# Decoder step: RWKV time mixing, attention and convolutional FFN, prompt plus samples

A Trainium2 kernel in raw Bass, and a series of changes to it. Each change is traced through the code, then its result is given.

The kernel runs 1024 prompt tokens and eight sampled sequences of eight tokens, 1088 columns in all, through RWKV time mixing, attention and feed-forward parts. In `rwkv_core` the columns form 17 chunks of 64: chunks 0 to 15 are the prompt and chunk `SC` = 16 holds the samples. Each stage in `ORDER` fills three PSUM banks, `3 * (st % 2) + g`, from TensorE, and VectorE or ScalarE takes them into SBUF, while GpSimd prepares `AMc` and the masked sample operands. `full` counts filled banks and `outd` or `outa` counts taken ones, and `free` makes TensorE wait until the stage two places earlier has been taken from the same bank. Banks 6 and 7 carry the prompt state from chunk to chunk under `stp` and `std`.

## The inputs

The reference program's inputs, by name, type and shape:

~~~text
x_prompt: float32 [1, 1024, 1024]
x_sample: float32 [8, 8, 1024]
state_shift: float32 [1, 8, 1024]
state_wkv: float32 [1, 8, 16, 64, 64]
cache_kv_w128: float32 [1, 8, 128, 2, 8, 64]
cache_kv_w512: float32 [1, 8, 512, 2, 8, 64]
cache_kv_w2048: float32 [1, 8, 1024, 2, 8, 64]
state_conv: float32 [2, 8, 2, 5632]
norm_g: float32 [2, 4, 1024]
rw_mu: float32 [1, 6, 1024]
rw_wr: float32 [1, 1024, 1024]
rw_wk: float32 [1, 1024, 1024]
rw_wv: float32 [1, 1024, 1024]
rw_wo: float32 [1, 1024, 1024]
rw_w0: float32 [1, 1024]
rw_w1: float32 [1, 1024, 64]
rw_w2: float32 [1, 64, 1024]
rw_a0: float32 [1, 1024]
rw_a1: float32 [1, 1024, 64]
rw_a2: float32 [1, 64, 1024]
rw_g1: float32 [1, 1024, 160]
rw_g2: float32 [1, 160, 1024]
rw_kk: float32 [1, 1024]
rw_ka: float32 [1, 1024]
rw_rk: float32 [1, 16, 64]
rw_lnx_g: float32 [1, 1024]
rw_lnx_b: float32 [1, 1024]
at_wqkv: float32 [1, 1024, 4608]
at_wo: float32 [1, 512, 1024]
ff_wup: float32 [2, 1024, 5632]
ff_conv_w: float32 [2, 3, 5632]
ff_conv_b: float32 [2, 5632]
ff_wdown: float32 [2, 2816, 1024]
~~~

## The kernel

This version passes the check below. Parts that the changes do not touch are left out, as marked.

~~~python
from contextlib import ExitStack
import numpy as np
import concourse.bass as bass
from concourse import mybir
F32 = mybir.dt.float32
ACT = mybir.ActivationFunctionType
ALU = mybir.AluOpType
AX = mybir.AxisListType
D, SEQ, NB, NS = 1024, 1024, 8, 8
P = 128
KT = D // P
T = SEQ + NB * NS
DFF = 2816
FT = DFF // P
PAIRS, HD, C = D // 128, 64, 64
NCH = T // C
GROUPS3 = ((128, 1), (512, 4), (2048, 16))
AP_ = 4
EPS, GN_EPS = 1e-6, 64e-5
DEC = float(np.exp(-0.5))
SCALE = HD ** -0.5
NEG = -1e30
TB = [(0, 384), (384, 384), (768, 320)]
class Machine:
    def __init__(self, nc, ctx):
        self.nc = nc
        sb = lambda n, w: ctx.enter_context(nc.sbuf_tensor("sb_" + n, [P, w], F32))
# ... lines 28 to 36 left out
        self.ps = ctx.enter_context(nc.psum_tensor("ps", [P, 8, 512], F32))
        self.norm_sems = [ctx.enter_context(nc.semaphore(f"norm_{n}")) for n in (
# ... lines 39 to 42 left out
def tiles(region, start, count, width):
    return region[:, start:start + count * width].rearrange("p (n w) -> p n w", w=width)
def load_constants(m, a):
    nc = m.nc
    with ExitStack() as ctx:
        loaded = ctx.enter_context(nc.semaphore("const_loaded"))
        block = ctx.enter_context(nc.Block())
        @block.vector
        def _(dve):
            dve.memset(m.eps[:, 0:1], EPS)
            dve.memset(m.eps[:, 1:2], GN_EPS)
        @block.sync
        def _(sp):
            sp.dma_start(m.X, a["xT"]).then_inc(loaded, 16)
            sp.dma_start(m.ng[:, :], a["ng"]).then_inc(loaded, 16)
            sp.dma_start(m.ident[:, :], a["c_ident"]).then_inc(loaded, 16)
            sp.dma_start(m.ones[:, :], a["c_ones"]).then_inc(loaded, 16)
            sp.wait_ge(loaded, 64)
# ... lines 61 to 70 left out
        def _(sp):
            if reload is not None:
                sp.dma_start(m.X, reload).then_inc(xin, 16)
        @block.scalar
        def _(act):
            for k in range(KT):
                if k >= 2:
                    act.wait_ge(summed, KT * u + k - 1)
                act.activation(sq[:, k % 2, :], src[:, k, :], ACT.Square).then_inc(squared, 1)
            act.wait_ge(summed, KT * u + KT)
            for b, (t0, n) in enumerate(TB):
                act.activation(rs[:, 0, t0:t0 + n], m.ps[:, b, 0:n], ACT.Sqrt,
                               bias=m.eps[:, 0:1], scale=1.0 / D).then_inc(rooted, 1)
        @block.tensor
        def _(pe):
            for k in range(KT):
                pe.wait_ge(squared, KT * u + k + 1)
                for b, (t0, n) in enumerate(TB):
                    mm = pe.matmul(m.ps[:, b, 0:n], m.ones[:, :], sq[:, k % 2, t0:t0 + n],
                                   start=(k == 0), stop=(k == KT - 1))
                mm.then_inc(summed, 1)
        @block.vector
        def _(dve):
            for b, (t0, n) in enumerate(TB):
                dve.wait_ge(rooted, 3 * u + b + 1)
                dve.reciprocal(rs[:, 1, t0:t0 + n], rs[:, 0, t0:t0 + n]).then_inc(inverted, 1)
            dve.wait_ge(inverted, 3 * u + 3)
            for k in range(KT):
                g = m.ng[:, gain * KT + k:gain * KT + k + 1]
                dve.scalar_tensor_tensor(out=m.H[:, k, :], in0=src[:, k, :], scalar=g, in1=rs[:, 1, :],
                                         op0=ALU.mult, op1=ALU.mult).then_inc(scaled, 1)
        @block.gpsimd
        def _(pool):
            if add:
                if reload is not None:
                    pool.wait_ge(xin, 16)
                for k in range(KT):
                    pool.wait_ge(scaled, KT * u + k + 1)
                    pool.tensor_tensor(m.X[:, k, :], m.X[:, k, :], m.H[:, k, :], ALU.add)
def ffn(m, a, layer):
    nc = m.nc
    PADW = SEQ + 2 + NB * (NS + 2)
    with ExitStack() as ctx:
        sem = lambda n: ctx.enter_context(nc.semaphore(f"ff{layer}_{n}"))
# ... lines 115 to 131 left out
            def keep_rows(tile, s):
                sp.wait_ge(kept, tile * 2 + 2)
                for q in range(2):
                    sp.dma_start(a["o_conv"][layer, bass.ds(tile + q * FT, 1)].rearrange("a p c -> p (a c)"),
                                 last2[:, 2 * s + q, :]).then_inc(stored[s], 16)
# ... lines 137 to 164 left out
        def _(pe):
            with pe.Fori(0, FT // 2) as i:
                for s in range(2):
                    pe.wait_ge(wload[s], i * 48 + 48)
                    for q in range(2):
                        for b, (t0, n) in enumerate(TB):
                            u = 6 * s + 3 * q + b
                            pe.wait_ge(padded, i * 12 + u + 1)
# ... lines 173 to 178 left out
            with pe.Fori(0, KT // 2) as i:
                for s in range(2):
                    pe.wait_ge(wd[s], i * 16 + 16)
                    for b, (t0, n) in enumerate(TB):
                        pe.wait_ge(out, i * 6 + 3 * s + b + 1)
                        for k in range(FT):
# ... lines 185 to 188 left out
        def _(act):
# ... lines 190 to 194 left out
            with act.Fori(0, FT // 2) as i:
                for s in range(2):
                    act.wait_ge(wload[s], i * 48 + 48)
                    act.wait_ge(conv, i * 4 + 2 * s + 1)
                    for q in range(2):
                        row = hp[:, 2 * s + q, :]
                        act.activation(pview(row)[:, :, 0:2],
                                       vec[:, s, 8 + 16 * q:24 + 16 * q].rearrange("p (b s) -> p b s", b=NB), ACT.Copy)
                        for b, (t0, n) in enumerate(TB):
                            act.wait_ge(up, i * 12 + 6 * s + 3 * q + b + 1)
                            src = m.ps[:, 3 * q + b, 0:n]
                            if b < 2:
                                act.activation(row[:, 2 + t0:2 + t0 + n], src, ACT.Copy).then_inc(padded, 1)
                            else:
                                act.activation(row[:, 2 + t0:2 + SEQ], src[:, 0:SEQ - t0], ACT.Copy)
                                act.activation(pview(row)[:, :, 2:2 + NS],
# ... lines 211 to 215 left out
            with act.Fori(0, KT // 2) as i:
                for s in range(2):
                    for b, (t0, n) in enumerate(TB):
                        act.wait_ge(down, i * 6 + 3 * s + b + 1)
                        act.activation(m.H[:, bass.ds(i * 2 + s, 1), t0:t0 + n].rearrange("p a t -> p (a t)"),
# ... lines 221 to 250 left out
def dense(m, name, w, kt, rhs, out):
    nc = m.nc
    with ExitStack() as ctx:
        sem = lambda n: ctx.enter_context(nc.semaphore(f"{name}_{n}"))
# ... lines 255 to 259 left out
        def _(sp):
            for s in range(2):
                sp.dma_start(wt[s], w[s]).then_inc(wload[s], 16)
            with sp.Fori(1, KT // 2) as i:
                for s in range(2):
                    sp.wait_ge(product, i * 6 - 6 + 3 * s + 3)
                    sp.dma_start(wt[s], w[bass.ds(i * 2 + s, 1)].rearrange(
                        "a p k c -> p (a k) c")).then_inc(wload[s], 16)
        @block.tensor
        def _(pe):
            with pe.Fori(0, KT // 2) as i:
                for s in range(2):
                    pe.wait_ge(wload[s], i * 16 + 16)
                    for b, (t0, n) in enumerate(TB):
                        pe.wait_ge(copied, i * 6 + 3 * s + b + 1)
                        for k in range(kt):
                            mm = pe.matmul(m.ps[:, 3 * s + b, 0:n], wt[s][:, k, :], rhs[:, k, t0:t0 + n],
                                           start=(k == 0), stop=(k == kt - 1))
                        mm.then_inc(product, 1)
        @block.scalar
        def _(act):
            for _u in range(6):
                act.nop().then_inc(copied, 1)
            with act.Fori(0, KT // 2) as i:
                for s in range(2):
                    for b, (t0, n) in enumerate(TB):
                        act.wait_ge(product, i * 6 + 3 * s + b + 1)
                        act.activation(out[:, bass.ds(i * 2 + s, 1), t0:t0 + n].rearrange("p a t -> p (a t)"),
                                       m.ps[:, 3 * s + b, 0:n], ACT.Copy).then_inc(copied, 1)
def store_y(m, a):
    nc = m.nc
    with ExitStack() as ctx:
        stored = ctx.enter_context(nc.semaphore("y_stored"))
        block = ctx.enter_context(nc.Block())
        @block.sync
        def _(sp):
            sp.dma_start(a["o_y"], m.X).then_inc(stored, 16)
            sp.wait_ge(stored, 16)
def rwkv_inputs(m, a, scratch):
    nc = m.nc
    L1 = 64 + 64 + 160
    MIXES = (("w", 1), ("a", 4), ("g", 5), ("r", 0), ("k", 2), ("v", 3))
    NU = 3 * PAIRS
    with ExitStack() as ctx:
        sem = lambda n: ctx.enter_context(nc.semaphore(f"in_{n}"))
# ... lines 305 to 342 left out
        def _(pool):
            pool.tensor_copy(last, m.H[:, :, SEQ - 1:T:NS]).then_inc(kept, 1)
# ... lines 345 to 363 left out
        def _(pe):
            u = 0
            for j, cols in enumerate(((0, 64), (64, 128), (128, 256), (256, 288))):
                src = (0, 1, 0, 0)[j]
                lo = 64 if j == 1 else 0
                if j == 0:
                    pe.wait_ge(params, 48)
                for b, (t0, n) in enumerate(TB):
                    if j >= 2:
                        pe.wait_ge(copied, 3 * (j - 2) + b + 1)
# ... lines 374 to 380 left out
            for j in range(3):
                with pe.Fori(0, PAIRS // 2) as i:
                    for s in range(2):
                        pe.wait_ge(wload[s], i * 16 + (16 + 64 * j))
                        pe.wait_ge(mixed, 32 + 8 * j)
                        for b, (t0, n) in enumerate(TB):
                            pe.wait_ge(copied, i * 6 + (24 * j + 3 * s + 6 + b + 1))
                            for k in range(KT):
                                mm = pe.matmul(m.ps[:, 3 * s + b, 0:n], wt[s][:, k, :],
                                               mix[(j + 1) % 2][:, k, t0:t0 + n],
                                               start=(k == 0), stop=(k == KT - 1))
                            mm.then_inc(product, 1)
        @block.scalar
        def _(act):
            for j, (tile, lo, rows, func) in enumerate(((0, 0, 64, ACT.Tanh), (0, 64, 64, ACT.Copy),
                                                        (1, 0, 128, ACT.Sigmoid), (2, 0, 32, ACT.Sigmoid))):
                for b, (t0, n) in enumerate(TB):
                    act.wait_ge(product, 3 * j + b + 1)
                    act.activation(lora[lo:lo + rows, tile, t0:t0 + n], m.ps[lo:lo + rows, 3 * (j % 2) + b, 0:n],
                                   func).then_inc(copied, 1)
            with act.Fori(0, NU // 2) as i:
                for s in range(2):
                    for b, (t0, n) in enumerate(TB):
                        act.wait_ge(product, i * 6 + (12 + 3 * s + b + 1))
                        act.activation(stage[:, s, t0:t0 + n], m.ps[:, 3 * s + b, 0:n], ACT.Copy).then_inc(copied, 1)
def rwkv_core(m, a, scratch):
    nc = m.nc
    G3 = [(0, 8), (8, 16), (16, NCH)]
    PC = NCH - 1
    SC = NCH - 1
    with ExitStack() as ctx:
        sem = lambda n: ctx.enter_context(nc.semaphore(f"rw_{n}"))
        consts, zeroed, loaded, prep_d, prep_a, bdin, copies, full, outd, outa, am, stp, std, masked, out_s, done = (
            sem(n) for n in ("consts", "zeroed", "loaded", "prep_d", "prep_a", "bdin", "copies", "psum_full", "dve_out",
                             "act_out", "level_mask", "state_psum", "state", "batch_masked",
                             "state_out", "pair_done"))
        row = lambda reg, n: reg[:, n * T:(n + 1) * T]
        ch = lambda t: t.rearrange("p (c s) -> p c s", s=C)
        V, G, RKR, Rt, Qt, Kk = (row(m.big, 10 + n) for n in range(6))
        SG, A, LS = (row(m.big, 19 + n) for n in range(3))
        EP, EI, Xs, Ts = (row(m.w, n) for n in range(4))
        lora = tiles(m.big, 16 * T, 3, T)
        offs = {"tmp": 0}
        def small(w):
            o = offs["tmp"]
            offs["tmp"] += w
            assert offs["tmp"] <= 5216
            return m.tmp[:, o:o + w]
        reset = small(T)
        lm = small(6 * C).rearrange("p (l j) -> p l j", l=6)
        ms = small(4 * C).rearrange("p (l j) -> p l j", l=4)
        two, bones = small(C), small(P)
        zeros, mean64 = m.w[:, 5 * T:5 * T + HD], m.w[:, 5 * T + HD:5 * T + HD + P]
        rowb = small(NB)
        lw2 = small(4 * P).rearrange("p (n j) -> p n j", n=4)
        pv = small(8)
        pend = small(PC + NB)
        qm = small(NB * (C + NS))
        sout = small(9 * HD).rearrange("p (n v) -> p n v", n=9)
# ... lines 440 to 451 left out
        def bank(st, g, lo=0, hi=P, c0=0, c1=None):
            n = G3[g][1] - G3[g][0] if c1 is None else c1
            return m.ps[lo:hi, 3 * (st % 2) + g, c0 * C:n * C].rearrange("p (c s) -> p c s", s=C)
        TAKER = {"sig": "a", "a": "a", "g": "a", "kn": "d", "at": "d", "kq": "d", "rb": "d", "rk": "d", "bt": "a",
                 "kt": "a", "vt": "a", "qt": "a", "bv": "a", "t0": "d"}
# ... lines 457 to 462 left out
        ORDER = list(TAKER)
        NST = len(ORDER)
# ... lines 465 to 467 left out
        def taken(st, g):
            who = TAKER[st]
            return 3 * sum(TAKER[x] == who for x in ORDER[:idx[st]]) + g + 1
        def wait_full(eng, i, st, g):
            eng.wait_ge(full, i * (3 * NST) + (3 * idx[st] + g + 1))
        def wait_taken(eng, i, st, g):
            sem, count = (outd, i * nd + taken(st, g)) if TAKER[st] == "d" else (outa, i * na + taken(st, g))
            eng.wait_ge(sem, count)
        block = ctx.enter_context(nc.Block())
# ... lines 477 to 494 left out
        def _(pool):
# ... lines 496 to 499 left out
            for i in range(PAIRS):
                for l in range(6):
                    for g, (c0, c1) in enumerate(G3):
                        if l == 0:
                            wait_taken(pool, i, "at", g)
                            wait_full(pool, i, "bt", g)
                        else:
                            wait_full(pool, i, f"t{l - 1}", g)
                            if l == 1:
# ... lines 509 to 512 left out
                wait_full(pool, i, "Y", 2)
                pool.tensor_tensor(um, bc(Uc[:, SC, :], NB), rowb.unsqueeze(2).broadcast_to([P, NB, HD]), ALU.mult)
                pool.tensor_tensor(vm, bc(VTc[:, SC, :], NB), rowb.unsqueeze(2).broadcast_to([P, NB, HD]),
                                   ALU.mult).then_inc(masked, 1)
        @block.scalar
        def _(act):
            for i in range(PAIRS):
                act.wait_ge(loaded, i * 96 + 96)
                for st, dst, func, bias in (("sig", SG, ACT.Sigmoid, PW0), ("a", A, ACT.Sigmoid, PA0), ("g", G, ACT.Copy, None)):
                    for g, (t0, n) in enumerate(TB):
                        wait_full(act, i, st, g)
                        src = m.ps[:, 3 * (idx[st] % 2) + g, 0:n]
                        if bias is None:
                            act.activation(dst[:, t0:t0 + n], src, func).then_inc(outa, 1)
                        else:
                            act.activation(dst[:, t0:t0 + n], src, func, bias=col(bias)).then_inc(outa, 1)
                act.wait_ge(prep_d, i * 7 + 1)
                act.activation(EP, Qt, ACT.Square).then_inc(prep_a, 1)
                wait_taken(act, i, "kn", 2)
                act.activation(EI, EI, ACT.Sqrt).then_inc(prep_a, 1)
                act.wait_ge(prep_d, i * 7 + 4)
                act.activation(EP, LS, ACT.Exp, scale=-DEC).then_inc(prep_a, 1)
                act.activation(EI, LS, ACT.Exp, scale=DEC).then_inc(prep_a, 1)
                act.activation(SG, SG, ACT.Exp, scale=-DEC).then_inc(prep_a, 1)
                act.drain()
                act.activation(pend[:, 0:PC], EP[:, C - 1:SEQ:C], ACT.Copy)
                act.activation(pend[:, PC:PC + NB], EP[:, SEQ + NS - 1:T:NS], ACT.Copy).then_inc(prep_a, 1)
                act.wait_ge(prep_d, i * 7 + 7)
                dst = qm.rearrange("p (b x) -> p b x", x=C + NS)[:, :, 0:NS]
                act.activation(dst, Qt[:, SEQ:T].rearrange("p (b s) -> p b s", b=NB), ACT.Copy).then_inc(copies, 1)
                def out(st, dst, scale=1.0):
                    for g, (c0, c1) in enumerate(G3):
                        wait_full(act, i, st, g)
                        act.activation(dst[:, c0:c1, :], bank(idx[st], g), ACT.Copy, scale=scale).then_inc(outa, 1)
                out("bt", BTc)
                out("kt", KTc)
                out("vt", VTc)
                out("qt", QTc)
                out("bv", BVc)
                out("G", Gc, scale=-1.0)
                out("U", Uc, scale=-1.0)
                for g, (c0, c1) in enumerate(G3):
                    t0, n = c0 * C, (c1 - c0) * C
                    wait_full(act, i, "Y", g)
                    act.activation(YT[:, t0:t0 + n], m.ps[:, 3 * (idx["Y"] % 2) + g, 0:n], ACT.Copy).then_inc(outa, 1)
                wait_taken(act, i, "mean", 2)
                act.activation(SQ2, YC, ACT.Square).then_inc(prep_a, 1)
                for g, (t0, n) in enumerate(TB):
                    wait_full(act, i, "var", g)
                    act.activation(RS2[:, t0:t0 + n], m.ps[:, 3 * (idx["var"] % 2) + g, 0:n], ACT.Sqrt,
                                   bias=m.eps[:, 1:2]).then_inc(outa, 1)
        @block.vector
        def _(dve):
            dve.nop().then_inc(done, 1)
            dve.wait_ge(zeroed, 1)
            dve.wait_ge(consts, 8 * 16)
            for i in range(PAIRS):
                dve.wait_ge(loaded, i * 96 + 96)
                dve.tensor_scalar(Qt, Kk, col(PKK), None, ALU.mult).then_inc(prep_d, 1)
                wait_taken(dve, i, "sig", 2)
                dve.tensor_tensor_scan(LS, reset, SG, 0.0, ALU.mult, ALU.add)
                dve.drain()
                dve.tensor_tensor(SG, LS, SG, ALU.subtract).then_inc(prep_d, 1)
                wait_taken(dve, i, "a", 2)
                dve.tensor_scalar(Ts, A, -1.0, col(PKA), ALU.add, ALU.mult)
                dve.drain()
                dve.scalar_tensor_tensor(out=Kk, in0=Ts, scalar=1.0, in1=Kk, op0=ALU.add, op1=ALU.mult)
                dve.drain()
                dve.scalar_tensor_tensor(out=RKR, in0=Rt, scalar=col(PRK), in1=Kk, op0=ALU.mult,
                                         op1=ALU.mult).then_inc(prep_d, 1)
                for g, (t0, n) in enumerate(TB):
                    wait_full(dve, i, "kn", g)
                    dve.tensor_scalar(EI[:, t0:t0 + n], m.ps[:, 3 * (idx["kn"] % 2) + g, 0:n], 1e-24, None,
                                      ALU.max).then_inc(outd, 1)
                dve.wait_ge(prep_a, i * 7 + 2)
                dve.reciprocal(Xs, EI)
                dve.drain()
                dve.tensor_tensor(Qt, Qt, Xs, ALU.mult).then_inc(prep_d, 1)
                dve.wait_ge(prep_d, i * 7 + 4)
                dve.tensor_tensor(A, A, Qt, ALU.mult).then_inc(prep_d, 1)
                dve.wait_ge(prep_a, i * 7 + 6)
                dve.wait_ge(prep_d, i * 7 + 5)
                dve.tensor_tensor(Rt, Rt, EP, ALU.mult).then_inc(prep_d, 1)
                dve.tensor_tensor(Qt, Qt, SG, ALU.mult).then_inc(prep_d, 1)
                dve.tensor_tensor(Bc, ch(A), ch(EI), ALU.mult)
                dve.tensor_tensor(Kc, ch(Kk), ch(EI), ALU.mult).then_inc(bdin, 1)
                def split(g):
                    c0, c1 = G3[g]
                    return [(c0, c1, int(g == 2))]
                for st, which, dst in (("at", 0, ATc), ("kq", 0, KQc), ("rb", 1, RBc), ("rk", 1, RKc)):
                    for g, (c0, c1) in enumerate(G3):
                        wait_full(dve, i, st, g)
                        for s0, s1, sampled in split(g):
                            mask = ms[:, which + 2 * sampled, :]
                            ins = dve.tensor_tensor(dst[:, s0:s1, :], bank(idx[st], g, 0, P, s0 - c0, s1 - c0),
                                                    bc(mask, s1 - s0), ALU.mult)
                        ins.then_inc(outd, 1)
                for g, (c0, c1) in enumerate(G3):
                    dve.wait_ge(am, i * 18 + g + 1)
                    dve.tensor_tensor(Yc[:, c0:c1, :], bc(two, c1 - c0), AMc[:, c0:c1, :], ALU.subtract)
                    wait_full(dve, i, "t0", g)
                    dve.tensor_tensor(Xc[:, c0:c1, :], bc(two, c1 - c0), bank(idx["t0"], g), ALU.subtract).then_inc(outd, 1)
                for l in range(1, 6):
                    for g, (c0, c1) in enumerate(G3):
                        wait_full(dve, i, f"t{l}", g)
                        dve.tensor_copy(Tc[:, c0:c1, :], bank(idx[f"t{l}"], g)).then_inc(outd, 1)
                    for st, dst in ((f"x{l}", Xc), (f"y{l}", Yc)):
                        if st in idx:
                            for g, (c0, c1) in enumerate(G3):
                                wait_full(dve, i, st, g)
                                dve.tensor_tensor(dst[:, c0:c1, :], dst[:, c0:c1, :], bank(idx[st], g),
                                                  ALU.subtract).then_inc(outd, 1)
                for g, (c0, c1) in enumerate(G3):
                    wait_full(dve, i, "H", g)
                    dve.tensor_copy(Hc[:, c0:c1, :], bank(idx["H"], g)).then_inc(outd, 1)
                for g, (c0, c1) in enumerate(G3):
                    wait_full(dve, i, "E", g)
                    dve.tensor_tensor(Ec[:, c0:c1, :], bc(two, c1 - c0), bank(idx["E"], g), ALU.subtract).then_inc(outd, 1)
                for g, (c0, c1) in enumerate(G3):
                    wait_full(dve, i, "N", g)
                    dve.tensor_tensor(Nc[:, c0:c1, :], bank(idx["N"], g, 0, P, 0, c1 - c0),
                                      pend[:, c0:c1].unsqueeze(2).broadcast_to([P, c1 - c0, HD]), ALU.mult).then_inc(outd, 1)
                wait_taken(dve, i, "N", 2)
                dve.tensor_copy(Sc[:, 0, :], Nc[:, 0, :]).then_inc(std, 1)
                for c in range(1, PC):
                    dve.wait_ge(stp, i * 16 + c)
                    dst = Sc[:, c, :] if c < PC - 1 else sout[:, 8, :]
                    dve.scalar_tensor_tensor(out=dst, in0=m.ps[:, 6 + c % 2, 0:HD], scalar=pend[:, c:c + 1],
                                             in1=Nc[:, c, :], op0=ALU.mult, op1=ALU.add).then_inc(std, 1)
                for g, (c0, c1) in enumerate(G3):
                    wait_full(dve, i, "W", g)
                    dve.tensor_tensor(Wc[:, c0:c1, :], BVc[:, c0:c1, :], bank(idx["W"], g), ALU.add).then_inc(outd, 1)
                for g, (t0, n) in enumerate(TB):
                    wait_full(dve, i, "mean", g)
                    dve.tensor_tensor(YC[:, t0:t0 + n], YT[:, t0:t0 + n], m.ps[:, 3 * (idx["mean"] % 2) + g, 0:n],
                                      ALU.subtract).then_inc(outd, 1)
                dve.wait_ge(stp, i * 16 + 16)
                dve.tensor_tensor(sout[:, 0:NB, :], m.ps[:, 6, :].rearrange("p (b v) -> p b v", b=NB), sbc, ALU.add)
                dve.drain()
                dve.tensor_tensor(sout[:, 0:NB, :], sout[:, 0:NB, :],
                                  pend[:, PC:PC + NB].unsqueeze(2).broadcast_to([P, NB, HD]), ALU.mult).then_inc(std, 1)
                wait_taken(dve, i, "var", 2)
                dve.reciprocal(SQ2, RS2)
                dve.drain()
                dve.scalar_tensor_tensor(out=YC, in0=YC, scalar=col(PLG), in1=SQ2, op0=ALU.mult, op1=ALU.mult)
                for g, (t0, n) in enumerate(TB):
                    wait_full(dve, i, "bonus", g)
                    dve.tensor_tensor(BB[:, t0:t0 + n], V[:, t0:t0 + n], m.ps[:, 3 * (idx["bonus"] % 2) + g, 0:n],
# ... lines 661 to 667 left out
        def _(pe):
            pe.wait_ge(zeroed, 1)
            pe.wait_ge(consts, 8 * 16)
            for i in range(PAIRS):
                def free(st, g):
                    if idx[st] >= 2:
                        wait_taken(pe, i, ORDER[idx[st] - 2], g)
                def blocks(st, parts):
                    for g, (t0, n) in enumerate(TB):
                        free(st, g)
                        for q, (lhs, rhs) in enumerate(parts):
                            mm = pe.matmul(m.ps[:, 3 * (idx[st] % 2) + g, 0:n], lhs, rhs[:, t0:t0 + n],
                                           start=(q == 0), stop=(q == len(parts) - 1))
                        mm.then_inc(full, 1)
                def chunks(st, parts, before=None, last=NCH):
                    for g, (c0, c1) in enumerate(G3):
                        free(st, g)
                        if before is not None:
                            before(g)
                        for c in range(c0, min(c1, last)):
                            for q, (lhs, rhs) in enumerate(parts):
                                for r in heads:
                                    mm = pe.matmul(m.ps[r, 3 * (idx[st] % 2) + g, (c - c0) * C:(c - c0 + 1) * C], lhs[r, c, :],
                                                   rhs[r, c, :] if len(rhs.shape) == 3 else rhs[r],
                                                   start=(q == 0), stop=(q == len(parts) - 1))
                        mm.then_inc(full, 1)
# ... lines 694 to 710 left out
                for l in range(1, 6):
                    def ready_t(g):
                        pe.wait_ge(am, i * 18 + 3 * l + g + 1)
                        wait_taken(pe, i, f"x{l - 1}" if l > 1 else "t0", g)
                    chunks(f"t{l}", [(AMc, Xc)], ready_t)
                    def ready_x(g):
                        wait_taken(pe, i, f"t{l}", g)
# ... lines 718 to 724 left out
                wait_taken(pe, i, "E", 2)
                for c in range(1, PC):
                    pe.wait_ge(std, i * 17 + c)
                    for r in heads:
                        mm = pe.matmul(m.ps[r, 6 + c % 2, 0:HD], Ec[r, c, :], Sc[r, c - 1, :], start=True, stop=True)
                    mm.then_inc(stp, 1)
                pe.wait_ge(std, i * 17 + PC)
                pe.wait_ge(copies, i * 1 + 1)
                for g, (c0, c1) in enumerate(G3):
                    free("W", g)
                    for c in range(c0, c1):
                        for r in heads:
                            dst = m.ps[r, 3 * (idx["W"] % 2) + g, (c - c0) * C:(c - c0 + 1) * C]
                            if c == 0:
                                mm = pe.matmul(dst, Qch[r, 0, :], zeros[r], start=True, stop=True)
                            elif c < PC:
                                mm = pe.matmul(dst, Qch[r, c, :], Sc[r, c - 1, :], start=True, stop=True)
                            else:
                                for b in range(NB):
                                    mm = pe.matmul(dst, qm[r, b * C:(b + 1) * C], sbc[r, b, :], start=(b == 0), stop=(b == NB - 1))
                    mm.then_inc(full, 1)
                chunks("U", [(Yc, Wc)], lambda g: wait_taken(pe, i, "W", g))
                for g, (c0, c1) in enumerate(G3):
                    free("Y", g)
                    wait_taken(pe, i, "U", g)
                    for c in range(c0, c1):
                        sampled = c == SC
                        if sampled:
                            for r in heads:
# ... lines 754 to 757 left out
                        for q, (lhs, rhs) in enumerate(((Sc, Rch), (Uc, RBc), (VTc, RKc))):
                            if q == 0 and (sampled or c == 0):
                                continue
                            for r in heads:
                                mm = pe.matmul(m.ps[r, 3 * (idx["Y"] % 2) + g, (c - c0) * C:(c - c0 + 1) * C],
                                               lhs[r, c - 1 if q == 0 else c, :], rhs[r, c, :],
                                               start=(q == (c == 0)) and not sampled, stop=(q == 2), skip_group_check=sampled)
                    mm.then_inc(full, 1)
                for g, (t0, n) in enumerate(TB):
                    free("mean", g)
                    wait_taken(pe, i, "Y", g)
                    pe.matmul(m.ps[:, 3 * (idx["mean"] % 2) + g, 0:n], mean64, YT[:, t0:t0 + n], start=True, stop=True).then_inc(full, 1)
                pe.wait_ge(masked, i * 1 + 1)
                for q, (lhs, rhs) in enumerate(((BTc, um), (KTc, vm))):
                    for r in heads:
                        mm = pe.matmul(m.ps[r, 6, :], lhs[r, SC, :], rhs[r].rearrange("p b v -> p (b v)"), start=(q == 0), stop=(q == 1))
                mm.then_inc(stp, 1)
                pe.wait_ge(prep_a, i * 7 + 7)
                blocks("var", [(mean64, SQ2)])
                blocks("bonus", [(bones, RKR)])
AO_TILE = 13
def prompt_attention(m, a, scratch):
    nc = m.nc
    with ExitStack() as ctx:
        sem = lambda n: ctx.enter_context(nc.semaphore(f"pa_{n}"))
# ... lines 783 to 789 left out
        Q, K, V, R = bt(0), bt(1), bt(2), bt(3)
        NMZ = [tiles(m.big, (4 + 3 * g) * T, 3, T) for g in range(3)]
        AO = tiles(m.big, AO_TILE * T, AP_, T)
        Vt = m.big[:, 17 * T:17 * T + 8 * P].rearrange("p (n j) -> p n j", n=8)
        COS, SIN = bt(18), bt(19)
        SM = [m.big[:, (20 * T + s * 1024):(20 * T + s * 1024 + 512)].rearrange("p (h k) -> p h k", h=2) for s in range(2)]
        PT = [m.big[:, (20 * T + s * 1024 + 512):(20 * T + s * 1024 + 1024)].rearrange("p (h k q) -> p h k q", h=2, k=2)
# ... lines 797 to 803 left out
        def tok(ap, g, i):
            if g == 0:
                return ap[..., i * P:(i + 1) * P]
            if g == 1:
                lead = "p" if len(ap.shape) == 2 else "p c"
                return ap[..., 0:SEQ].rearrange(f"{lead} (n j r) -> {lead} n r j", n=2, r=4)[..., i // 4, i % 4, :]
            lead = "p" if len(ap.shape) == 2 else "p c"
            return ap[..., 0:SEQ].rearrange(f"{lead} (j r) -> {lead} r j", r=16)[..., 2 * i:2 * i + 2, :]
        def stationary(ap, g, i):
            if g < 2:
                return [(slice(0, P), tok(ap, g, i))]
            one = ap[:, 0:SEQ].rearrange("p (j r) -> p r j", r=16)
            return [(slice(64 * r, 64 * r + 64), one[:, 2 * i + r, :]) for r in range(2)]
        def before(g, i):
            return (i - 1 if g == 0 and i else i - 4 if g == 1 and i >= 4 else None)
        block = ctx.enter_context(nc.Block())
        @block.sync
# ... lines 821 to 839 left out
        def _(pe):
            pe.sem_inc(proj, 45)
            pe.wait_ge(consts, 64)
            with pe.Fori(0, AP_) as i:
                for g in range(3):
                    def product(s, base, dest):
                        pe.wait_ge(wl[3 * g + s], i * 16 + 16)
                        for b, (t0, n) in enumerate(TB):
                            if s == 2:
                                pe.wait_ge(ptd, i * 18 + 6 * g + b + 1)
                            for k in range(KT):
                                mm = pe.matmul(m.ps[:, base + b, 0:n], slots[3 * g + s][:, k, :], m.H[:, k, t0:t0 + n],
                                               start=(k == 0), stop=(k == KT - 1))
                            mm.then_inc(proj, 1)
                    def rotate(n_, src, base):
                        for b, (t0, n) in enumerate(TB):
                            pe.wait_ge(pta, i * 27 + 9 * g + 3 * n_ + b + 1)
                            pe.matmul(m.ps[:, base + b, 0:n], rot, src[:, t0:t0 + n], start=True, stop=True).then_inc(proj, 1)
                    if g:
                        pe.wait_ge(pt, i * 24 + 8 * g)
                    else:
                        pe.wait_ge(merged, i * 1 + 1)
                    product(0, 0, Q)
# ... lines 863 to 869 left out
                    for i8 in range(8):
                        for rows, lhs in stationary(V, g, i8):
                            dst = m.ps[rows, 6 + i8 // 4, (i8 % 4) * P:(i8 % 4 + 1) * P]
                            if g < 2:
                                mm = pe.transpose(dst, lhs, m.ident[:, :])
                            else:
                                mm = pe.matmul(dst, lhs, m.ident[:, :], start=True, stop=True)
                        if i8 % 4 == 3:
# ... lines 878 to 880 left out
                    def scores(n):
                        if n >= 2:
                            pe.wait_ge(biased, i * 24 + 8 * g + n - 1)
                        for h in range(2):
                            r = slice(64 * h, 64 * h + 64)
                            for q, kt in ((0, before(g, n)), (1, n)):
                                if kt is None:
                                    continue
                                lhs = tok(Q[r], g, n) if g < 2 else R[r, n * P:(n + 1) * P]
                                mm = pe.matmul(m.ps[:, 2 * (n % 2) + h, q * P:(q + 1) * P], lhs, tok(K[r], g, kt),
                                               start=True, stop=True)
                        mm.then_inc(sfull, 1)
                    def turn(n):
                        pe.wait_ge(expd, i * 24 + 8 * g + n + 1)
                        if n >= 2:
                            pe.wait_ge(pt, i * 24 + 8 * g + n - 1)
                        for h in range(2):
                            for q in range(2):
                                if q or before(g, n) is not None:
                                    mm = pe.transpose(m.ps[:, 4 + n % 2, (2 * h + q) * P:(2 * h + q + 1) * P],
                                                      SM[n % 2][:, h, q * P:(q + 1) * P], m.ident[:, :])
                        mm.then_inc(ptfull, 1)
# ... lines 903 to 938 left out
                    def exps(n):
                        act.wait_ge(maxed, i * 24 + 8 * g + n + 1)
                        lo = 0 if before(g, n) is not None else P
                        for h in range(2):
                            ins = act.activation(SM[n % 2][:, h, lo:2 * P], SM[n % 2][:, h, lo:2 * P], ACT.Exp,
                                                 bias=nm[:, n, h:h + 1], accum_out=zz[:, n, h:h + 1])
                        ins.then_inc(expd, 1)
                    def take(n):
                        act.wait_ge(ptfull, i * 24 + 8 * g + n + 1)
                        if n >= 2:
                            act.wait_ge(nfull, i * 24 + 8 * g + n - 1)
                        ps = m.ps[:, 4 + n % 2, :].rearrange("p (h k q) -> p h k q", h=2, k=2)
                        lo = 0 if before(g, n) is not None else 1
                        act.activation(PT[n % 2][:, :, lo:2, :], ps[:, :, lo:2, :], ACT.Copy).then_inc(pt, 1)
# ... lines 953 to 962 left out
        def _(dve):
            dve.wait_ge(consts, 64)
            dve.nop().then_inc(merged, 1)
            with dve.Fori(0, AP_) as i:
# ... lines 967 to 1002 left out
                N, M, Z = ([NMZ[g][:, c, 0:SEQ] for g in range(3)] for c in range(3))
# ... lines 1004 to 1026 left out
def sampled_attention(m, a, scratch):
    nc = m.nc
    NK, CW = 9, (320, 512, 512)
    ROUNDS = NB // 2
    with ExitStack() as ctx:
        sem = lambda n: ctx.enter_context(nc.semaphore(f"sa_{n}"))
# ... lines 1033 to 1037 left out
        AO = tiles(m.big, AO_TILE * T, AP_, T)
# ... lines 1039 to 1051 left out
        def _(sp):
            for n, t in enumerate((q12, k12, v12)):
                sp.dma_start(t.rearrange("p g c t -> p (g c) t"), scratch[n].rearrange("n p t -> p n t")).then_inc(qkv_in, 16)
            with sp.Fori(0, ROUNDS) as i:
                for b in range(2):
                    sp.wait_ge(sfull, i * 1 + 1)
                    sp.dma_start(kt[b], a["kT"][bass.ds(i * 2 + b, 1)].rearrange("a p n k -> p (a n) k")).then_inc(kin[b], 16)
                sp.wait_ge(biased, i * 3 + 3)
                sp.dma_start(mask, a["c_smask"][bass.ds(i, 1)].rearrange("a p k -> p (a k)")).then_inc(mk, 16)
                for b in range(2):
                    sp.wait_ge(ofull, i * 1 + 1)
                    sp.dma_start(vv[b], a["vc"][bass.ds(i * 2 + b, 1)].rearrange("a p n k -> p (a n) k")).then_inc(vin[b], 16)
        @block.gpsimd
        def _(pool):
            pool.memset(small(3840, 1536), 0.0).then_inc(zeroed, 1)
        @block.tensor
        def _(pe):
# ... lines 1069 to 1076 left out
            with pe.Fori(0, ROUNDS) as i:
# ... lines 1078 to 1099 left out
                for b in range(2):
                    pe.wait_ge(vin[b], i * 16 + 16)
                    for c in range(AP_):
                        for n in range(12):
# ... lines 1104 to 1107 left out
                            if b == 0 and c == 0 and n in (0, 4, 8):
                                pe.wait_ge(pt, i * 4 + (n // 4 + 1 if n < 8 else 4))
                            mm = pe.matmul(m.ps[:, 7, (4 * b + c) * 16:(4 * b + c + 1) * 16], lhs, rhs, start=(n == 0), stop=(n == 11))
                mm.then_inc(ofull, 1)
# ... lines 1112 to 1158 left out
def hybrid_step(nc, a):
    rkv = nc.dram_tensor("rkv_scratch", [3 * PAIRS, P, T], F32, kind="Internal").ap()
    qkv = nc.dram_tensor("qkv_scratch", [3, 3 * AP_, P, NB * NS], F32, kind="Internal").ap()
# ... lines 1162 to 1182 left out
def _tiled(w):
    k, n = w.shape
    return np.ascontiguousarray(w.reshape(k // P, P, n // P, P).transpose(2, 1, 0, 3))
def _channels(x):
    t, c = x.shape
    return np.ascontiguousarray(x.T.reshape(c // P, P, t).transpose(1, 0, 2))
def _constants():
# ... lines 1190 to 1210 left out
    c["c_reset"] = np.tile(r, (P, 1))
# ... lines 1212 to 1219 left out
    pos = np.concatenate([np.arange(SEQ), np.tile(SEQ + np.arange(NS), NB)]).astype(f)
# ... lines 1221 to 1245 left out
def _by_channel(v):
    return np.ascontiguousarray(np.moveaxis(v.reshape(*v.shape[:-1], -1, P), -1, 0).reshape(P, -1))
# ... lines 1248 to 1287 left out
def _ffn_arrays(inp):
    r = {}
    r["wup"] = np.stack([_tiled(w) for w in np.asarray(inp["ff_wup"])])
    r["wdown"] = np.stack([_tiled(w) for w in np.asarray(inp["ff_wdown"])])
    cw, cb, st = (np.asarray(inp[n]) for n in ("ff_conv_w", "ff_conv_b", "state_conv"))
    vec = np.zeros((2, FT, P, 40), np.float32)
    cc = np.concatenate([cw, cb[:, None]], 1).reshape(2, 4, 2, FT, P)
    vec[..., 0:8] = cc.transpose(0, 3, 4, 2, 1).reshape(2, FT, P, 8)
    st = st.reshape(2, NB, 2, 2, FT, P)
    vec[..., 8:40] = st.transpose(0, 4, 5, 3, 1, 2).reshape(2, FT, P, 32)
    r["ffv"] = vec
    return r
_OUTS = {"o_y": (P, KT, T), "o_shift": (P, KT, 1 + NB), "o_state": (PAIRS, P, 9, HD),
         "o_k": (3 * AP_, P, T), "o_v": (3 * AP_, P, T), "o_conv": (2, 2 * FT, P, 2 + 2 * NB)}
def kernel(**inputs):
# ... lines 1303 to 1309 left out
    aps = {n: nc.dram_tensor(n, list(v.shape), F32, kind="ExternalInput").ap() for n, v in arrays.items()}
    aps |= {n: nc.dram_tensor(n, list(s), F32, kind="ExternalOutput").ap() for n, s in _OUTS.items()}
# ... lines 1312 to 1325 left out
~~~

## The check

Each version is built for the chip and then run in the instruction-level simulator with its race detector on. The run must end, and the outputs must be finite and agree with the reference within bounds. A version can fail by a data race (a PSUM bank conflict among them), a semaphore race, a deadlock, NaN or inf, wrong values, a read of memory that it has not written, or a refusal by the build. The simulator fills memory that was never written with NaN and refuses most reads of bytes that still belong to an earlier tile.

## Change 1, to the kernel above

This one passes the check and is taken as given; some later changes start from it.

~~~diff
--- before.py
+++ after.py
@@ -405,7 +405,7 @@
                         act.activation(stage[:, s, t0:t0 + n], m.ps[:, 3 * s + b, 0:n], ACT.Copy).then_inc(copied, 1)
 def rwkv_core(m, a, scratch):
     nc = m.nc
-    G3 = [(0, 8), (8, 16), (16, NCH)]
+    G3 = [(0, 6), (6, 12), (12, NCH)]
     PC = NCH - 1
     SC = NCH - 1
     with ExitStack() as ctx:
@@ -598,7 +598,7 @@
                 dve.tensor_tensor(Kc, ch(Kk), ch(EI), ALU.mult).then_inc(bdin, 1)
                 def split(g):
                     c0, c1 = G3[g]
-                    return [(c0, c1, int(g == 2))]
+                    return [(c0, c1, 0)] if g < 2 else [(c0, PC, 0), (SC, SC + 1, 1)]
                 for st, which, dst in (("at", 0, ATc), ("kq", 0, KQc), ("rb", 1, RBc), ("rk", 1, RKc)):
                     for g, (c0, c1) in enumerate(G3):
                         wait_full(dve, i, st, g)
~~~

## Change 2, on top of change 1

This one passes the check and is taken as given; a later change starts from it.

~~~diff
--- before.py
+++ after.py
@@ -551,8 +551,7 @@
                 out("bv", BVc)
                 out("G", Gc, scale=-1.0)
                 out("U", Uc, scale=-1.0)
-                for g, (c0, c1) in enumerate(G3):
-                    t0, n = c0 * C, (c1 - c0) * C
+                for g, (t0, n) in enumerate(TB):
                     wait_full(act, i, "Y", g)
                     act.activation(YT[:, t0:t0 + n], m.ps[:, 3 * (idx["Y"] % 2) + g, 0:n], ACT.Copy).then_inc(outa, 1)
                 wait_taken(act, i, "mean", 2)
~~~

## Change 3, to the kernel above

~~~diff
--- before.py
+++ after.py
@@ -405,7 +405,7 @@
                         act.activation(stage[:, s, t0:t0 + n], m.ps[:, 3 * s + b, 0:n], ACT.Copy).then_inc(copied, 1)
 def rwkv_core(m, a, scratch):
     nc = m.nc
-    G3 = [(0, 8), (8, 16), (16, NCH)]
+    G3 = [(0, 6), (6, 12), (12, NCH)]
     PC = NCH - 1
     SC = NCH - 1
     with ExitStack() as ctx:
~~~

The change regroups the seventeen chunks in `G3` as six, six and five, and leaves `split` as it was. Two things are to be checked: whether the `Y` matmuls of chunk `SC` preserve the finished sums sharing its bank, and whether `split(g)` gives every prompt chunk the prompt mask in `ms` and chunk `SC` the sampled one.

With c0 at 12, the printed `Y` matmuls of chunk 16 write columns 256 to 319, while chunks 12 to 15 hold columns 0 to 255 of the bank and are issued first. The printed chunk-16 terms carry `start` False, and the Trainium skill's PSUM page says that even a set first_mm clears bits and not data. No printed `Y` matmul returns to columns 0 to 255, so the printed matmuls leave the sums sharing the bank intact.

`split(2)` now returns one piece, (12, 17, 1). The flag `int(g == 2)` marks all five chunks as sampled, so `ms[:, which + 2 * sampled, :]` is row 2 for `at` and `kq` and row 3 for `rb` and `rk`. Those rows belong to chunk 16, which is eight sequences of eight tokens, as `np.tile(SEQ + np.arange(NS), NB)` lays out. Chunks 12 to 15 are each 64 consecutive tokens of one prompt and need rows 0 and 1.

TensorE then uses the wrongly masked `RBc` and `RKc` of chunks 12 to 15 in `Y`. Semaphore counts are unchanged and chunk 16 keeps its own mask, but sums among prompt tokens 768 to 1023 come out wrong and flow into the later layers.

Verdict: it gives wrong values.

Result: the version gave wrong values.

~~~text
output 0 (1, 1024, 1024): relative error 2.261e-01 (under 2e-2 is asked for); farthest at (0, 970, 407): 3.811938762664795 for -3.225677967071533
output 1 (8, 8, 1024): relative error 5.987e-06 (under 2e-2 is asked for); farthest at (3, 4, 604): 2.8106350898742676 for 2.810717821121216
output 2 (1, 1, 1024): relative error 1.310e-07 (under 2e-2 is asked for); farthest at (0, 0, 848): 3.27897310256958 for 3.2789723873138428
output 3 (1, 1, 16, 64, 64): relative error 3.047e-02 (under 2e-2 is asked for); farthest at (0, 0, 15, 44, 35): 0.10319223254919052 for 0.4186379909515381
output 4 (1, 1, 128, 2, 8, 64): relative error 3.935e-01 (under 2e-2 is asked for); farthest at (0, 0, 104, 0, 5, 3): -1.0304807424545288 for 1.8450655937194824
[cut]
~~~

## Change 4, on top of change 1

~~~diff
--- before.py
+++ after.py
@@ -629,6 +629,7 @@
                     wait_full(dve, i, "E", g)
                     dve.tensor_tensor(Ec[:, c0:c1, :], bc(two, c1 - c0), bank(idx["E"], g), ALU.subtract).then_inc(outd, 1)
                 for g, (c0, c1) in enumerate(G3):
+                    c1 = min(c1, PC)
                     wait_full(dve, i, "N", g)
                     dve.tensor_tensor(Nc[:, c0:c1, :], bank(idx["N"], g, 0, P, 0, c1 - c0),
                                       pend[:, c0:c1].unsqueeze(2).broadcast_to([P, c1 - c0, HD]), ALU.mult).then_inc(outd, 1)
~~~

The change caps `c1` at `PC` in the VectorE loop that scales stage `N` into `Nc`, so chunk `SC` is no longer read or written there. Two things are to be checked: whether every group still holds a non-empty range after the cap, and whether every chunk of `Nc` that a later instruction reads is still written.

`PC` is 16, and in the version it starts from `G3` is (0, 6), (6, 12) and (12, 17). `min(c1, PC)` leaves the first two alone and turns the third into (12, 16). The groups hold 6, 6 and 4 chunks, so no operand has a zero count. The last read is columns 0 to 255 of its bank. Each group still issues one instruction with `then_inc(outd, 1)`, so `wait_taken(dve, i, "N", 2)` and TensorE's waits on this stage see the same three increments.

The printed readers of `Nc` are `dve.tensor_copy(Sc[:, 0, :], Nc[:, 0, :])` and the loop `for c in range(1, PC)`, which reads `Nc[:, c, :]` for c 1 to 15. Chunks 0 to 15 are exactly what the capped loop writes, and slot 16 has no reader there. The sampled states come from `m.ps[:, 6, :]` plus `sbc`, scaled by `pend[:, PC:PC + NB]`, and do not pass through `Nc`. The rebound `c1` lasts one iteration, because the following `W` loop unpacks `G3` afresh and still covers chunk 16.

Verdict: it passes the check.

Result: the version passed the check.

## Change 5, on top of change 2

~~~diff
--- before.py
+++ after.py
@@ -628,6 +628,7 @@
                     wait_full(dve, i, "E", g)
                     dve.tensor_tensor(Ec[:, c0:c1, :], bc(two, c1 - c0), bank(idx["E"], g), ALU.subtract).then_inc(outd, 1)
                 for g, (c0, c1) in enumerate(G3):
+                    c1 = min(c1, PC)
                     wait_full(dve, i, "N", g)
                     dve.tensor_tensor(Nc[:, c0:c1, :], bank(idx["N"], g, 0, P, 0, c1 - c0),
                                       pend[:, c0:c1].unsqueeze(2).broadcast_to([P, c1 - c0, HD]), ALU.mult).then_inc(outd, 1)
~~~

The change bounds the VectorE loop over stage `N` at `PC`, which leaves the last slot of `Nc` unwritten by it. Two things are to be checked: whether all later reads of `Nc` stay within chunks 0 to `PC - 1`, and whether the shortened `bank`, `pend` and `Nc` slices agree in shape and name the same chunks in each group.

The state chain starts with `Nc[:, 0, :]` and continues in `for c in range(1, PC)`, whose `scalar_tensor_tensor` takes `in1=Nc[:, c, :]`. With `PC` = 16 that reads chunks 0 to 15. The other inputs there are `m.ps[:, 6 + c % 2, 0:HD]` and `pend[:, c:c + 1]`. The result at c = 15 goes to `sout[:, 8, :]`, and the eight sampled slots of `sout` are computed from bank 6, `sbc` and `pend` alone. Slot 16 of `Nc` thus has no printed reader.

After the cap the groups are (0, 6), (6, 12) and (12, 16). `bank(idx["N"], g, 0, P, 0, c1 - c0)` gives [128, 6, 64] twice and then [128, 4, 64] from columns 0 to 255. The `pend` slice is broadcast to `[P, c1 - c0, HD]`, the same shapes, and `Nc[:, c0:c1, :]` has 6, 6 and 4 chunks. All three slices keep the lower ends of the version it starts from, so bank chunk 0 still meets chunk c0. `pend` columns 0 to 15 are the prompt chunk ends taken from `EP[:, C - 1:SEQ:C]`, one for each chunk written. `outd` still rises once per group.

Verdict: it passes the check.

Result: the version passed the check.
